# A change to a kernel

A Trainium2 kernel in raw Bass. Each change is traced through the code before it is run; then its result is given, and at the end why.

## The inputs

From the reference program:

~~~python
D_MODEL = 1024
BATCH = 1
SEQ = 256
DEPTH = 2
GRID_W = 64
CTX_LEN = 256
D_MIX = 1024
HEAD_DIM = 64
EPS = 1e-6
A_GROUPS = 4
A_WIDTH = A_GROUPS * HEAD_DIM
CHUNK = 128
B_HEADS = 8
B_KV_HEADS = 2
B_GROUP = B_HEADS // B_KV_HEADS
B_WIDTH = B_HEADS * HEAD_DIM
B_KV_WIDTH = B_KV_HEADS * HEAD_DIM
Q_BLOCK = 128
ATTN_SCALE = HEAD_DIM ** -0.5
ROPE_THETA = 10000.0
HALF_ROT = HEAD_DIM // 2
ROPE_FREQS = HALF_ROT // 2
C_HEADS = 4
C_WIDTH = C_HEADS * HEAD_DIM
M_CHUNK = 128
F_BIAS_LO = 3.0
F_BIAS_HI = 6.0
SPLIT_SIZES = (A_WIDTH, A_WIDTH, A_WIDTH,
               B_WIDTH, B_KV_WIDTH, B_KV_WIDTH, B_WIDTH,
               C_WIDTH, C_WIDTH, C_WIDTH, C_WIDTH, C_WIDTH, 4 * C_HEADS)
D_IN = 3 * A_WIDTH + 2 * B_WIDTH + 2 * B_KV_WIDTH + 5 * C_WIDTH + 4 * C_HEADS
N_MIXERS = 2
N_A_LAYERS = (DEPTH + 1) // 2
N_B_LAYERS = DEPTH // 2
ATTN_SCALE_2 = HEAD_DIM ** -0.5
A_DILATED = ((128, 1), (512, 4), (2048, 16))
A_N_GROUPS = 3
B_HEADS_2 = D_MODEL // HEAD_DIM
def setup_inputs(seed=0):
    out = dict(first_inputs(seed))
    for name, value in second_inputs(seed + 1).items():
        if name != "x":
            out[name + "_2"] = value
    return out
def setup_inputs(seed=0):
    import zlib
    import numpy as np
    out = dict(_drawn_inputs(seed))
    spreads = {}
    factors = {'b_ada': 4.506,
     'g_norm': 5.502,
     'b_s': 8.0,
     'g_q': 8.0,
     'g_k': 8.0,
     'g_head': 8.0,
     'norm_mix_2': 8.0,
     'norm_ffn_2': 4.813,
     'rel_bias_2': 4.696,
     'a_q_norm_2': 8.0,
     'a_k_norm_2': 8.0,
     'b_f_bias_2': 8.0,
     'b_q_norm_2': 8.0,
     'b_k_norm_2': 8.0,
     'router_group_b_2': 7.751,
     'router_expert_b_2': 8.0}
    for name, (base, spread) in spreads.items():
        noise = np.random.default_rng([zlib.crc32(name.encode()), seed]).standard_normal(out[name].shape)
        drawn = base * np.exp(spread * noise) if base else spread * noise
        out[name] = __import__('jax').numpy.asarray(drawn.astype(out[name].dtype))
    for name, factor in factors.items():
        out[name] = (out[name] * factor).astype(out[name].dtype)
    return out
~~~

## The kernel

This version passes the check below. Parts that the changes do not touch are left out, as marked.

~~~python
from contextlib import ExitStack
import numpy as np
import concourse.bass as bass
from concourse import mybir
F32 = mybir.dt.float32
F32R = mybir.dt.float32r
ALU = mybir.AluOpType
ACT = mybir.ActivationFunctionType
AX = mybir.AxisListType
D = 1024
KB = D // 128
T = 4
# ... lines 13 to 19 left out
D_IN = 3344
# ... lines 21 to 32 left out
CHUNKS = [(3072, 3344), (1024, 1536), (512, 1024), (0, 512), (2048, 2560), (2560, 3072), (1536, 2048)]
CTX_LAST = [(3328, 3344), (1280, 1536), None, None, (2304, 2560), (2560, 2816), None]
VC, VCC, VC2, VG, VNM, VNF, VBS = 0, 8, 16, 24, 40, 56, 72
NVA = 80
K_ID, K_J, K_U, K_L, K_MU, K_ML, K_ONE, K_COS, K_SIN, K_W4, K_EPS, K_D1, K_D2, K_D3, K_H, K_SIDES, K_SUM = \
    0, 128, 256, 384, 512, 640, 768, 896, 1024, 1152, 1156, 1157, 1165, 1168, 1192, 1208, 1210
# ... lines 39 to 46 stand in the diff
OUTPUTS_BLOCK1 = 6
SIDE_CHUNK = (6, 5)
def max_steps(group):
    t0, blocks, _ = group
    return [(t, a) for t in range(2) for a in range(2)] if blocks == 4 else [(None, a) for a in range(2)]
def ring_items():
    items = []
# ... lines 54 to 62 stand in the diff
        for kind, layer, c in MODS_BEHIND[0].get(n, ()):
            chunk(kind, layer, c * 512, c * 512 + 512)
        if n + 1 < len(CHUNKS):
            items.append(("win", 0, *CHUNKS[n + 1], 1))
    for c in MODS_DURING[0]:
        chunk("ada2", 0, c * 512, c * 512 + 512)
    for n in range(2):
        chunk("wout", 0, n * 512, n * 512 + 512)
    for n, (lo, hi) in enumerate(CHUNKS):
# ... lines 72 to 78 left out
    for half in range(2):
# ... lines 80 to 86 left out
    for half in range(2):
# ... lines 88 to 93 left out
    for half in range(2):
# ... lines 95 to 98 left out
def build(nc, A, out):
    es = ExitStack()
    with es:
# ... lines 102 to 106 left out
        X = sb("X", T * D).rearrange("p (t d) -> p t d", t=T)
        xt_at = nc.sbuf_base
        assert xt_at == ring_at + 4 * (RING * SLOT + T * D)
        XT = sb("XT", KB * 512).rearrange("p (k n) -> p k n", k=KB)
        p_at = nc.sbuf_base
        Pf = sb("P", T * D_IN)
        P = Pf.rearrange("p (t d) -> p t d", t=T)
        q_at = nc.sbuf_base
        Qf = sb("Q", 5120)
# ... lines 116 to 133 left out
        VA, VB, VD = sb("VA", NVA), sb("VB", 48), sb("VD", 96)
        vrows = Qf[:, 4000:4384]
        silu_c = sb("silu_c", 40)
        M1 = sb("M1", 96).rearrange("p (l s j) -> p l s j", l=2, s=2)
        M2 = sb("M2", 96).rearrange("p (l j) -> p l j", l=2)
        A1 = sb("A1", 32).rearrange("p (l s j) -> p l s j", l=2, s=2)
# ... lines 140 to 148 left out
        RELB = sb("RELB", 48, rows=33)
# ... lines 150 to 163 left out
        WL = split("WL", RING * SLOT, ring_at).rearrange("p (c n) -> p c n", c=RING)
        XH = split("XH", KB * 512, q_at).rearrange("p (k n) -> p k n", k=KB)
# ... lines 166 to 171 stand in the diff
        def bank(b, lo=0, hi=512):
            return ps[:, b * 512 + lo:b * 512 + hi]
# ... lines 174 to 183 left out
        ss, rstd = sm(4), sm(4)
# ... lines 185 to 200 left out
        def S(name):
            if name not in sem:
                sem[name] = es.enter_context(nc.semaphore(name))
            return sem[name]
        full = [S(f"slot_full_{i}") for i in range(RING)]
        hk_hi = [S(f"hk_hi_{i}") for i in range(6)]
        hk_lo = [S(f"hk_lo_{i}") for i in range(4)]
# ... lines 208 to 214 stand in the diff
                     "out_done", "chain_pool", "gf_in", "rel_in", "moe_dve", "vec_in", "ada_used", "ada_rows_sb", "ada_sums_done", "ada_cols0", "x_in_0", "x_in_1", "x_in_2", "x_in_3",
                     "bz_tanh", "bz_silu", "zm_exp", "b_hi", "b_lo", "b_used", "y_hi", "y_lo", "gains", "xt_hi", "xt_lo", "win_lo", "win_used",
# ... lines 217 to 222 left out
            def up(self, name, k=1):
                self.n[name] = self.n.get(name, 0) + k
                return self.n[name]
# ... lines 226 to 228 left out
        for it in items:
            flat += [it + item for item in MOE_ITEMS] if it[0] == "moe" else [it]
        index = {}
        for n, it in enumerate(flat):
# ... lines 233 to 238 left out
        for n, it in enumerate(flat):
# ... lines 240 to 256 left out
        for n, it in enumerate(flat):
# ... lines 258 to 290 left out
            elif kind in ("awout", "bwout"):
                if first:
                    released.append(("out_first", 1 + (kind == "bwout")))
                else:
                    outs += 3 if it[2] == 0 else 1
                    released.append(("outp", outs))
                continue
            else:
                released.append(("w_lo", 48 * it[1] + MOE_ITEMS.index(it[2:4]) + 1))
                continue
            released.append(("proj", units))
# ... lines 302 to 316 stand in the diff
            x, part = MOE_ITEMS[m]
# ... lines 318 to 320 left out
        GI = Pf[:, 13092:13096].bitcast(mybir.dt.int32)
# ... lines 322 to 327 left out
        def _(sp):
# ... lines 329 to 387 left out
            for t in LAT:
                sp.wait_ge(S("x_tile"), X_MOE[1] - 3 + t)
                sp.dma_start(out[0, (t - 2) * 128:(t - 1) * 128, :], X[:, t, :]).then_inc(S("out_done"), 16)
# ... lines 391 to 470 left out
        def pool_block2(pool):
            def table(part, v, dst, sem_):
                pair, g = v // 3, v % 3
                base = hankel[part, g, 16 * g + 2 * pair:16 * g + 2 * pair + 2, :]
# ... lines 475 to 480 stand in the diff
                table(0, v, HBH[:, v], hk_hi[v])
            for v in range(4):
                table(1, v, HBL[:, v], hk_lo[v])
            def out_low(kind, q):
                it, w, hi, lo = out_block(kind, q)
                pool.wait_ge(S("wo_hi"), 16 + q + 1)
                nc.gpsimd.tensor_tensor(lo, w, hi.bitcast(F32), ALU.subtract).then_inc(S("wo_lo"), 1)
# ... lines 488 to 499 left out
        def act_block2(act, c, link, norm, transposed_rows, evict, from_dve, rstd_small, exponentials, row_sums, row_logs, gate_rows_out, s_):
            def split_x(n, half):
                act.wait_ge(S("xt_act"), 4 * n + 2 * half - 2)
                act.wait_ge(S("xt_dve"), 4 * n + 2 * half - 2)
# ... lines 504 to 521 left out
            def qkv(item_kind, chunks, first, gain, beside=None):
                def high(n, k):
                    high_of(item_kind, chunks, first, n, k)
                def transposed(dst, col):
                    for t in range(2):
                        act.wait_ge(S("p2a"), c.up("p2a"))
                        s_.activation(dst[:, :, 128 * t:128 * t + 128],
                                      bank(4 + t).rearrange("p (a n) -> p a n", a=4), ACT.Identity,
                                      scale=G2[:, col:col + 1]).then_inc(S("a2p"), 1)
                def out(kind, dst, t):
                    if kind == "v":
                        evict(dst[:, t, :], lambda b: b)
                    else:
                        u = c.up("evict") - 1
                        act.wait_ge(S("proj"), u + 1)
                        s_.activation(PTf[:, 512 * t:512 * t + 512], bank(u % 4), ACT.Copy)
                        s_.activation(Ef[:, 512 * t:512 * t + 512], bank(u % 4), ACT.Square).then_inc(S("evict"), 1)
                act.wait_ge(S("pv"), c.at("units"))
                before = None
                for n, (kind, _, dst) in enumerate(chunks):
# ... lines 542 to 554 left out
                    before = (dst, gain + (kind == "k")) if kind != "v" else None
# ... lines 556 to 602 left out
            def root_of_squares(t):
                link(s_.activation(XS[:, t, :], X[:, t, :], ACT.Square, accum_out=ss[:, t:t + 1]))
                s_.activation(rstd[:, t:t + 1], ss[:, t:t + 1], ACT.Sqrt, scale=1.0 / D, bias=eps).then_inc(S("a2d"), 1)
# ... lines 606 to 609 left out
            def moe(i):
# ... lines 611 to 614 left out
                for k in range(0, KB, 2):
                    act.wait_ge(S("xs_T"), c.up("xs_T", 2) - 1)
                    s_.activation(XT[:, k, 256:512], bank(k, 256, 512), ACT.Identity, scale=A2[:, i, 1, k:k + 1]
                                  ).then_inc(S("xt_act"), 1)
# ... lines 619 to 628 left out
                def high(m):
                    item_ready(act, first + m)
                    if m == 2:
                        act.wait_ge(S("px"), 8 * i + 8)
                    if m >= CONV:
                        name, value = conv_used(i, m - CONV)
                        act.wait_ge(S(name), value)
                    s_.activation(WP[:, (m + 1) % CONV, 0], slot(first + m), ACT.Copy).then_inc(S("w_hi"), 1)
                def exponential(n):
                    from_dve()
                    s_.activation(R[:, 48:48 + n], R[:, 48:48 + n], ACT.Exp).then_inc(S("a2d"), 1)
                def sorted_tokens(half):
# ... lines 641 to 647 left out
                    s_.activation(XP[:, 0, ks], XT[:, ks, 0:256], ACT.Copy).then_inc(S("x_hi"), 1)
# ... lines 649 to 693 left out
        def dve_block2(dve, c, invert_rstd, link, to, tt, ts, from_act, from_pe, ada_ops, ada_cols, pending, mods, norm, row_max, split_max, columns_of, out_proj, v):
            def split_x(n, half):
                dve.wait_ge(S("y_hi"), 2 * n + half - 1)
                ks = slice(4 * half, 4 * half + 4)
                tt(YP[:, 1, ks], XR[:, ks], YP[:, 0, ks].bitcast(F32), ALU.subtract).then_inc(S("y_lo"), 1)
            def low_of(item_kind, chunks, first, n, k):
# ... lines 700 to 705 left out
                tt(b[:, 1], w, b[:, 0].bitcast(F32), ALU.subtract).then_inc(S("b_lo"), 1)
# ... lines 707 to 711 left out
            def qkv(item_kind, chunks, first, mod=None, beside={}):
                ops = iter(())
                def low(n, k):
                    low_of(item_kind, chunks, first, n, k)
                    next(ops, None)
                before = None
                for n in range(len(chunks) + 1):
                    if before in ("q", "k"):
                        for t in range(2):
                            dve.wait_ge(S("evict"), c.up("evict"))
# ... lines 722 to 752 left out
                    before = chunks[n][0]
# ... lines 754 to 764 left out
            def moe(i):
                for k in range(1, KB, 2):
                    dve.wait_ge(S("xs_T"), c.up("xs_T", 2))
                    ts(XT[:, k, 256:512], bank(k, 256, 512), A2[:, i, 1, k:k + 1], op0=ALU.mult).then_inc(S("xt_dve"), 1)
# ... lines 769 to 781 left out
                def low(m):
                    dve.wait_ge(S("w_hi"), 48 * i + m + 1)
                    b = WP[:, (m + 1) % CONV]
                    tt(b[:, 1], slot(first + m), b[:, 0].bitcast(F32), ALU.subtract).then_inc(S("w_lo"), 1)
# ... lines 786 to 1066 left out
        def pe_block2(pe, c, mm, tp, keep_warm, ada, norm_by_tile, unit, project, from_dve, head, max_rows_transposed, row_bank, gate_rows, out_proj, gate_sets):
# ... lines 1068 to 1072 left out
            def qkv(item_kind, chunks, first, x, mod=False, beside={}):
                before = None
# ... lines 1075 to 1078 left out
                for n in range(len(chunks)):
# ... lines 1080 to 1108 left out
                    before = chunks[n][0]
# ... lines 1110 to 1295 left out
            def dilated_attention(half):
# ... lines 1297 to 1319 left out
                def scores_of(u):
# ... lines 1321 to 1323 left out
                    b, shift = 2 * (u % 2), SHIFT3[:, p % 2]
                    blocks = ((0, 256, 0, 0), (256, 384, 1, 128)) if g == 0 else ((0, 128, 0, 0), (128, 256, 1, 128))
# ... lines 1326 to 1452 left out
            pe.wait_ge(S("mods_done"), 3)
# ... lines 1454 to 1488 left out
        XS = Pf[:, 0:T * D].rearrange("p (t d) -> p t d", t=T)
# ... lines 1490 to 1505 left out
        def _(pool):
            nc.gpsimd.memset(RELB[32:33, :], NEG).then_inc(S("chain_pool"), 1)
            pool.dma_start(RELB[0:32, :], A["rel_bias_2"]).then_inc(S("rel_in"), 16)
            pool.wait_ge(S("chain_pool"), 1)
            pool.wait_ge(S("const_in"), 16)
# ... lines 1511 to 1518 stand in the diff
                it, w, hi, _ = win_block(q)
                if q % 4 == 0:
                    item_ready(pool, it)
                if q >= 4:
                    name, value = win_block_used(q - 4)
                    pool.wait_ge(S(name), value)
                nc.gpsimd.tensor_copy(hi, w).then_inc(S("chain_pool"), 1)
                chained += 1
            high(0)
            for q in range(56):
# ... lines 1529 to 1532 left out
                nc.gpsimd.tensor_tensor(lo, w, hi.bitcast(F32), ALU.subtract).then_inc(S("win_lo"), 1)
            for l in range(2):
                tiles = slice(0, T) if l == 0 else slice(2, T)
                for half, w in enumerate((CQ, CV)):
                    pool.wait_ge(S("bz_tanh"), 2 * l + half + 1)
                    e, x = P[:, tiles, w:w + 256], P[:, tiles, BZ + 256 * half:BZ + 256 * half + 256]
                    nc.gpsimd.tensor_scalar(e, e, 0.5, 0.5, ALU.mult, ALU.add).then_inc(S("chain_pool"), 1)
# ... lines 1540 to 1550 left out
        def _(act):
            c = Count()
            s_ = nc.scalar
            def link(ins):
                ins.then_inc(S("chain_act"), 1)
                act.wait_ge(S("chain_act"), c.up("chain_act"))
# ... lines 1557 to 1575 left out
            act.dma_start(Pf[0:33, 5000:5000 + 3 * HANKEL], A["bucket_onehot"]).then_inc(S("oh_in"), 16)
            for t in range(T):
                act.dma_start(X[:, t, :], A["ctx" if t < 2 else "x"][0, (t % 2) * 128:(t % 2) * 128 + 128, :]
                              ).then_inc(S(f"x_in_{t}"), 16)
            assert n == 9, n
            act.wait_ge(S("vec_cols"), 1)
            s_.activation(silu_c[:, 0:24], VA[:, 0:24], ACT.Tanh, scale=0.5).then_inc(S("silu_e"), 1)
# ... lines 1583 to 1594 stand in the diff
                roots_ready()
                for t in tiles:
                    act.wait_ge(S("x_tile"), c.up("x_tile"))
                    link(s_.activation(XS[:, t, :], X[:, t, :], ACT.Square, accum_out=ss[:, t:t + 1]))
                    s_.activation(rstd[:, t:t + 1], ss[:, t:t + 1], ACT.Sqrt, scale=1.0 / D, bias=eps
                                  ).then_inc(S("a2d"), 1)
                    from_dve()
                    s_.activation(XS[:, t, :], X[:, t, :], ACT.Identity, scale=rstd[:, t:t + 1]
                                  ).then_inc(S("xs"), 1)
            def twice_normalized_rows():
                roots_ready()
                for t in LAT:
                    y = XS[:, t - 2, :]
                    act.wait_ge(S("x_tile"), c.up("x_tile"))
                    s_.activation(XS[:, t, :], X[:, t, :], ACT.Square, accum_out=ss[:, t:t + 1]).then_inc(S("a2d"), 1)
# ... lines 1610 to 1612 left out
                    s_.activation(rstd[:, t:t + 1], ss[:, t - 2:t - 1], ACT.Sqrt, scale=1.0 / D, bias=NM[:, t:t + 1]
                                  ).then_inc(S("a2d"), 1)
                    s_.activation(rstd[:, t - 2:t - 1], ss[:, t:t + 1], ACT.Sqrt, scale=1.0 / D, bias=eps
                                  ).then_inc(S("a2d"), 1)
                    from_dve()
                    s_.activation(XS[:, t, :], y, ACT.Identity, scale=rstd[:, t:t + 1]).then_inc(S("xs"), 1)
            def norm(tiles, scale, shift, mods=0, dst=None):
                normalized_rows(tiles)
                if mods:
                    act.wait_ge(S("mods_done"), mods)
                transposed_rows(tiles, scale, shift, dst)
# ... lines 1624 to 1634 stand in the diff
                def high(k):
# ... lines 1636 to 1652 stand in the diff
                s_.activation(dst, src(bank(u % 4)), ACT.Copy).then_inc(S("evict"), 1)
            def from_dve():
                act.wait_ge(S("d2a"), c.up("d2a"))
            def tanh(dst, src, scale=0.5):
                s_.activation(dst, src, ACT.Tanh, scale=scale).then_inc(S("a2d"), 1)
            def rstd_small(dst, src, n):
                from_dve()
                s_.activation(dst, src, ACT.Sqrt, scale=1.0 / n, bias=eps).then_inc(S("a2d"), 1)
# ... lines 1661 to 1669 left out
            def post(l, ci, L):
                if ci == 0:
                    from_dve()
                    link(s_.activation(BB[:, 0:32], BB[:, 0:32], ACT.Exp, scale=-1.0))
                    s_.activation(BB[:, 0:32], BB[:, 0:32], ACT.Ln, bias=ones[:, 0:1]).then_inc(S("a2d"), 1)
# ... lines 1675 to 1726 left out
            def block1(l):
# ... lines 1728 to 1748 left out
                act.wait_ge(S("evict"), c.at("evict"))
                for half, w in enumerate((CQ, CV)):
                    s_.activation(P[:, L[0]:T, w:w + 256], P[:, L[0]:T, BZ + 256 * half:BZ + 256 * half + 256],
                                  ACT.Tanh, scale=0.5).then_inc(S("bz_tanh"), 1)
# ... lines 1753 to 1774 left out
        def _(dve):
            c = Count()
            v = nc.vector
            def link(ins):
                ins.then_inc(S("chain_dve"), 1)
                dve.wait_ge(S("chain_dve"), c.up("chain_dve"))
            def to(name, ins):
                ins.then_inc(S(name), 1)
                dve.wait_ge(S(name), c.up(name))
            def tt(out_, a, b, op):
                return v.tensor_tensor(out_, a, b, op)
            def ts(out_, a, s1, s2=None, op0=ALU.mult, op1=ALU.add):
                return v.tensor_scalar(out_, a, s1, s2, op0, op1) if s2 is not None else \
                    v.tensor_scalar(out_, a, s1, None, op0)
            def from_act():
                dve.wait_ge(S("a2d"), c.up("a2d"))
            def from_pe():
                dve.wait_ge(S("p2d"), c.up("p2d"))
# ... lines 1793 to 1828 left out
            def ada(kind, l, ch):
# ... lines 1830 to 1845 left out
            def ada_copy(l, ch):
                a = ada_index(l, ch)
                dve.wait_ge(S("ada_used"), 2 * a + 2)
                to("ada_rows_sb", v.tensor_copy(ada_copy_at(a), ada_rows_at(a)))
            def ada_sums(flushes, chunks):
                dve.wait_ge(S("ada_cols0"), flushes)
                for l, ch in chunks:
                    ins = tt(M1[:, l, :, 4 * ch:4 * ch + 4], ada_cols_at(ada_index(l, ch)).rearrange("p (s j) -> p s j", s=2),
                             rows(VB[:, l * 24 + 4 * ch:l * 24 + 4 * ch + 4], 2), ALU.add)
                to("ada_sums_done", ins)
            def mods(kind, l):
                ada_cols()
                if kind == "ada":
                    for s in range(2):
                        ins = v.scalar_tensor_tensor(A1[:, l, s, :], M1[:, l, s, 8:16], 1.0,
                                                     VA[:, VG + 8 * l:VG + 8 * l + 8], ALU.add, ALU.mult)
                        if s == 0:
                            link(ins)
                else:
                    for s, (at, col) in enumerate(((VNM, 8), (VNF, 32))):
                        ins = v.scalar_tensor_tensor(A2[:, l, s, :], M2[:, l, col:col + 8], 1.0,
                                                     VA[:, at + 8 * l:at + 8 * l + 8], ALU.add, ALU.mult)
# ... lines 1868 to 1873 stand in the diff
                to("d2a", v.reciprocal(r_, r_))
# ... lines 1875 to 1898 stand in the diff
                to("d2a", v.memset(gtmp[:, 0:1], 0.0))
# ... lines 1900 to 1903 left out
                link(ts(x if sigmoid else e, e, 0.5, 0.5))
# ... lines 1905 to 1958 left out
                to("d2a", v.scalar_tensor_tensor(BB[:, 0:32], LF, -1.0, LF, ALU.mult, ALU.max))
# ... lines 1960 to 2016 left out
            def attention_block1(l, gate_exponents):
# ... lines 2018 to 2032 left out
                def shift(g):
# ... lines 2034 to 2098 left out
            def block1(l):
# ... lines 2100 to 2106 left out
                    to("d2p", v.tensor_copy(Ef[:, 0:512], bank(5)))
# ... lines 2108 to 2125 left out
                for k, (lo, hi) in enumerate(CHUNKS):
# ... lines 2127 to 2129 left out
                    if k == 6 and l == 1:
                        ada_cols()
                        to("d2p", v.memset(gtmp[:, 0:1], 0.0))
                    before = [[it[1:] for it in MODS_BEHIND[0].get(k - n, ())] if l == 0 else [] for n in (1, 2)]
                    for it in before[0]:
# ... lines 2135 to 2141 stand in the diff
                    if l == 0 and k == 0:
                        dve.wait_ge(S("rows_in"), 16 * ROWS_EARLY)
                        link(ts(GQK[:, :, 0:64], GQK[:, :, 0:64], 0.125))
                    if l == 0 and k == 5:
                        dve.wait_ge(S("rows_late"), 16 * ROWS_LATE)
                        to("gains", ts(G2[:, 0:4:2], G2[:, 0:4:2], 0.125))
# ... lines 2148 to 2267 left out
                    if n == 6 and l == 0:
                        head_sums(l, (0, 1))
# ... lines 2270 to 2287 stand in the diff
        @block.tensor
        def _(pe):
            c = Count()
            mm = nc.tensor.matmul
            def tp(o, i):
                n = i.shape[0]
                return nc.tensor.transpose(o, i, ident[0:n, 0:n])
# ... lines 2295 to 2298 left out
            tp(bank(6, 128, 224), vrows[0:96, 256:384]).then_inc(S("vec_T"), 1)
# ... lines 2300 to 2303 left out
            def ada(sides, to=None):
                a, n = c.up("ada") - 1, c.up("ada_dve")
                pe.wait_ge(S("dve_freed"), 2 * n)
                to = bank(6 + a % 2, 0, 8) if to is None else to
                for s in range(sides):
                    for j in range(4):
                        ins = mm(to[:, 4 * s + j:4 * s + j + 1], acc[:, n % 2, n // 2 % 2, 128 * j:128 * j + 128],
                                 ones[:, 0:1], start=True, stop=True)
# ... lines 2312 to 2317 stand in the diff
                    w = slot(n).rearrange("p (k n) -> p k n", k=4)
                    for k in range(4):
                        ins = mm(ada_rows_at(a)[32 * k:32 * k + 32, :], silu_c[:, 4 * half + k:4 * half + k + 32], w[:, k, :],
                                 start=(half == 0), stop=(half == 1))
                    ins.then_inc(S("ada_used"), 1)
            def ada_row_cols(chunks):
                flushes = c.up("flushes") - 1
                if flushes > 4:
                    pe.wait_ge(S("ada_sums_done"), flushes)
                for l, ch in chunks:
                    a = ada_index(l, ch)
                    pe.wait_ge(S("ada_rows_sb"), a + 1)
                    for j in range(4):
# ... lines 2331 to 2348 stand in the diff
                def warm_blocks(blocks):
                    for k in blocks:
                        keep_warm(1, k, 128, last)
                def transposes(t, blocks):
                    for k in blocks:
                        ins = tp(bank(k, 128 * t, 128 * t + 128), XS[:, t, 128 * k:128 * k + 128])
                        if t == tiles[-1]:
                            ins.then_inc(S("xs_T"), 1)
                for t in tiles[:-1]:
                    pe.wait_ge(S("xs"), c.up("xs"))
# ... lines 2359 to 2364 left out
                pe.wait_ge(S("xs"), c.up("xs"))
                transposes(tiles[-1], range(KB))
                if before_chunks:
                    pe.wait_ge(S("xt_act"), c.at("xt_act") + 1)
                    keep_warm(before_chunks, 0)
                pe.wait_ge(S("xt_act"), c.up("xt_act", 4))
                pe.wait_ge(S("xt_dve"), c.up("xt_dve", 4))
            def unit(fill):
                u = c.up("proj") - 1
                if u >= 4:
                    pe.wait_ge(S("evict"), u - 3)
                fill(bank(u % 4)).then_inc(S("proj"), 1)
# ... lines 2377 to 2386 left out
            def project_split(n, behind):
                w = CHUNKS[n][1] - CHUNKS[n][0]
                us = [c.up("proj") - 1 for _ in range(T)]
                for k in range(KB):
# ... lines 2391 to 2395 left out
                    for t in range(T):
                        if k == 0 and us[t] >= 4:
                            pe.wait_ge(S("evict"), us[t] - 3)
# ... lines 2399 to 2401 left out
                        ins = mm(b, XL[:, k, cols], hi, start=False, stop=(k == KB - 1))
                        if k == KB - 1:
# ... lines 2404 to 2411 stand in the diff
                return slice(64 * i, 64 * i + 64)
            def max_rows_transposed(at):
                pe.wait_ge(S("max_rows"), c.up("max_rows"))
                tp(bank(at, 0, 128), NH.rearrange("p i n -> p (i n)")).then_inc(S("max_T"), 1)
# ... lines 2416 to 2425 left out
            def attention_block1(l):
# ... lines 2427 to 2429 left out
                def step(n):
                    g, t, a = steps[n]
                    t0, blocks, kv = groups[g]
# ... lines 2433 to 2451 left out
                def values(u):
                    g, kb = units[u]
                    _, blocks, kv = groups[g]
# ... lines 2455 to 2498 left out
            def out_proj(kind, l, tiles, lhs, last_blocks=None):
                pe.wait_ge(S("evict"), c.at("proj"))
                for t in tiles:
                    for n in range(2):
# ... lines 2503 to 2507 left out
                        if last_blocks and u == outp0[0]:
                            project(b, t, its, 0, 512, 512, lhs=lhs, blocks=range(6))
                            last_blocks()
                            pe.wait_ge(S("evict"), c.at("proj"))
# ... lines 2512 to 2573 left out
                if l == 0:
                    keep_warm(1, 4)
# ... lines 2576 to 2585 stand in the diff
                    for d in range(2):
                        mm(bank(4, 16 * d, 16 * d + 16), tri[d], LF[:, 16 * d:16 * d + 16], start=True, stop=True)
                    mm(bank(4, 32, 64), ones, LF, start=True, stop=True).then_inc(S("p2d"), 1)
                    for g in range(4):
                        ins = tp(bank(5, 128 * g, 128 * g + 128), WS[:, l, g, :])
                    ins.then_inc(S("p2d"), 1)
                def columns_and_mixed_values():
                    from_dve(2)
                    tp(bank(4, 64, 192)[0:32, :], Z).then_inc(S("p2d"), 1)
# ... lines 2595 to 2598 left out
                    ins.then_inc(S("p2d"), 1)
                def largest():
                    from_dve()
                    tp(bank(4, 192, 224), zmax.to_broadcast([32, 128])).then_inc(S("p2d"), 1)
                behind = (sums_and_groups, columns_and_mixed_values, largest)
                for k, (lo, hi) in enumerate(CHUNKS):
# ... lines 2605 to 2607 left out
                    for t in range(T) if l == 1 else ():
                        r = (lo, hi) if (l == 0 or t >= 2) else CTX_LAST[k]
                        if r:
                            unit(lambda b: project(b, t, its, r[0] - lo, r[1] - lo, hi - lo))
# ... lines 2612 to 2618 stand in the diff
                    if l == 1 and k > 0:
                        ada(1)
                    if l == 1 and k == 6:
                        ada(1)
                def rows_of_z(n_, q):
# ... lines 2624 to 2628 left out
                    ins.then_inc(S("p2d"), 1)
# ... lines 2630 to 2648 left out
                if l == 0:
                    pe.wait_ge(S("evict"), c.at("proj"))
                    keep_warm(1, 0)
                from_dve(2)
                pe.wait_ge(S("evict"), c.at("proj"))
# ... lines 2654 to 2661 left out
                ins.then_inc(S("p2d"), 1)
                pe.wait_ge(S("num_used"), 8 * l + len(mlstm_units(l)))
                gate_rows([M1[:, l, s, 16:24] for s in range(gate_sets[0])])
                def y_blocks(kbs):
                    from_dve()
                    for kb in kbs:
                        unit(lambda b: [tp(b[:, 128 * t:128 * t + 128], P[:, t, YB[kb]:YB[kb] + 128]) for t in L][-1])
                if l == 1:
                    keep_warm(3, 7)
                y_blocks((0, 1))
                out_proj("wout", l, L, lambda kb, t: P[:, t, BQ + 128 * (kb - 2):BQ + 128 * (kb - 1)] if 2 <= kb < 6
# ... lines 2673 to 2693 stand in the diff
def constants():
    k = np.zeros((128, NK), np.float32)
# ... lines 2696 to 2706 left out
        for half, at in ((0, s // 64), (1, s % 64)):
# ... lines 2708 to 2752 left out
~~~

## The check

Each version is built for the chip and then run in the instruction-level simulator with its race detector on. The run must end, and the outputs must be finite and agree with the reference within bounds. A version can fail by a data race, a semaphore race, a deadlock, NaN or inf, wrong values, a read of memory that it has not written, or a refusal by the build. The simulator fills memory that was never written with NaN and refuses most reads of bytes that still belong to an earlier tile.

## Change 1, to the kernel above

~~~diff
--- before.py
+++ after.py
@@ -39,8 +39,9 @@
 NK = 1230
 HANKEL = 384
 DILATION = ((128, 1), (512, 4), (2048, 16))
-MODS_BEHIND = ({0: (('ada', 0, 4), ('ada', 0, 5)), 1: (('ada', 1, 0),), 2: (('ada', 1, 1), ('ada', 1, 2)), 3: (('ada', 1, 3),), 4: (('ada', 1, 4), ('ada', 1, 5))},
+MODS_BEHIND = ({1: (('ada', 0, 4), ('ada', 0, 5)), 2: (('ada', 1, 0), ('ada', 1, 1)), 3: (('ada', 1, 2), ('ada', 1, 3)), 4: (('ada', 1, 4), ('ada', 1, 5))},
                {0: (('ada2', 0, 3),), 1: (('ada2', 0, 4),), 2: (('ada2', 0, 5),), 3: (('ada2', 0, 6),), 4: (('ada2', 0, 7),), 5: (('ada2', 0, 8),), 6: (('ada2', 0, 9),)})
+FIRST_MODS = (0, 2, 1, 3)
 MODS_DURING = ((0, 1, 2), (10, 11))
 GROUPS = ([(2, 4, 0), (2, 4, 1), (0, 2, 0), (0, 2, 1)], [(2, 4, 0), (2, 4, 1)])
 UNITS_BLOCK1 = 20
@@ -54,9 +55,10 @@
     def chunk(kind, layer, lo, hi):
         for half in range(2):
             items.append((kind, layer, lo, hi, half))
-    for c in range(4):
-        chunk("ada", 0, c * 512, c * 512 + 512)
-    chunk("win", 0, *CHUNKS[0])
+    for half in range(2):
+        for c in FIRST_MODS[2 * half:2 * half + 2]:
+            chunk("ada", 0, c * 512, c * 512 + 512)
+        items.append(("win", 0, *CHUNKS[0], half))
     for n in range(len(CHUNKS)):
         if n + 1 < len(CHUNKS):
             items.append(("win", 0, *CHUNKS[n + 1], 0))
@@ -166,6 +168,7 @@
         XL = split("XL", KB * 512, xt_at).rearrange("p (k n) -> p k n", k=KB)
         YP = split("YP", 2 * KB * 256, xt_at).rearrange("p (s k n) -> p s k n", s=2, k=KB)
         PH = split("PH", 12288, p_at)
+        HK = [[PH[0:48, 7000 + (3 * a + g) * HANKEL:7000 + (3 * a + g + 1) * HANKEL] for g in range(3)] for a in range(2)]
         OH = split("OH", 2048, x_at)
         ps = es.enter_context(nc.psum_tensor("ps", [128, 4096], F32))[:, :]
         hankel = nc.dram_tensor("hankel", [2, 3, 48, HANKEL], F32).ap()
@@ -208,7 +211,7 @@
         items = ring_items()
         for name in ("const_in", "rows_in", "rows_late", "x_in", "oh_in", "chain_dve", "chain_act", "pe_freed", "dve_freed",
                      "vec_T", "vec_cols", "silu_e", "silu_done", "ada_sums", "ada_cols", "mods_done",
-                     "sq_sum", "xs", "xs_T", "xt_act", "xt_dve", "proj", "evict", "a2d", "d2a", "p2d", "d2p",
+                     "sq_sum", "xs", "xs_T", "xs_dve", "mods_half", "xt_act", "xt_dve", "proj", "evict", "a2d", "d2a", "p2d", "d2p",
                      "p2a", "a2p", "row_scores", "row_max", "row_sum", "row_log", "max_rows", "max_T", "shift_rows", "scores", "probs",
                      "pv", "o_used", "xs_hi", "xs_lo", "w0_hi", "w0_lo", "rounded", "gate_rows", "gate_rows_sb", "yT", "yT_act", "yT_dve", "outp", "out_first", "wo_hi", "wo_lo", "wo_lo_dve", "o_hi", "o_lo", "hk_ps", "hk_sb", "hk_out", "hk_in",
                      "moe_gu", "moe_exp", "moe_hid", "moe_T", "moe_hT", "w_hi", "w_lo", "w_used", "h_lo", "x_hi", "x_lo",
@@ -302,15 +305,17 @@
         def used(n):
             r = released[n]
             return [(S(name), value) for name, value in (r if isinstance(r, list) else [r])]
-        ADA_ORDER = [(0, ch) for ch in range(4)] + [it[1:] for n in range(7) for it in MODS_BEHIND[0].get(n, ())]
+        ADA_ORDER = [(0, ch) for ch in FIRST_MODS] + [it[1:] for n in range(7) for it in MODS_BEHIND[0].get(n, ())]
         def ada_index(l, ch):
             return ADA_ORDER.index((l, ch))
         def ada_rows_at(a):
-            return bank(3 + a % 3) if a < 4 else bank(4 + a % 3)
+            return bank((0, 2, 4, 5)[a]) if a < 4 else bank(4 + a % 3)
         def ada_copy_at(a):
             return acc[:, a % 2, a // 2 % 2, :]
         def ada_cols_at(a):
-            return bank(7 - a % 2 if a < 4 else 7, 8 * a, 8 * a + 8)
+            return bank((1, 3, 4, 5)[a] if a < 4 else 7, 8 * a, 8 * a + 8)
+        def first_home(k):
+            return (4, 5, 6, 7, 6, 7, 4, 5)[k]
         def unit_moe(i, x, t):
             return 20 * i + MOE_UNITS.index((x, t)) + 1
         def conv_used(i, m):
@@ -475,6 +480,7 @@
                 cols = 256 if g == 0 else 128
                 src = bass.AP(tensor=base.tensor, offset=base.offset, ap=[[1, 128], [HANKEL, 2], [1, cols]])
                 pool.dma_start(dst[:, :, 0:cols], src.bitcast(F32R)).then_inc(sem_, 16)
+            pool.wait_ge(S("hk_out"), 16)
             pool.wait_ge(S("x_tile"), X_BLOCK1)
             nc.gpsimd.tensor_copy(jrev, K[:, K_J:K_J + 128]).then_inc(S("rounded"), 1)
             for v in range(6):
@@ -1511,8 +1517,7 @@
             nc.gpsimd.tensor_copy(ones_r, ones).then_inc(S("rounded"), 1)
             pool.wait_ge(S("hk_sb"), 1)
             pool.dma_start(hankel.rearrange("a g c j -> c (a g) j"),
-                           Qf[0:48, 0:6 * HANKEL].rearrange("c (g j) -> c g j", g=6)).then_inc(S("hk_out"), 16)
-            pool.wait_ge(S("hk_out"), 16)
+                           Pf[0:48, 7000:7000 + 6 * HANKEL].rearrange("c (g j) -> c g j", g=6)).then_inc(S("hk_out"), 16)
             chained = 1
             def high(q):
                 nonlocal chained
@@ -1583,12 +1588,13 @@
             def roots_ready():
                 link(s_.activation(warm, eps, ACT.Sqrt))
             def first_rows():
+                roots_ready()
                 for t in range(T):
                     act.wait_ge(S(f"x_in_{t}"), 16)
                     link(s_.activation(XS[:, t, :], X[:, t, :], ACT.Square, accum_out=ss[:, t:t + 1]))
                 s_.activation(rstd, ss, ACT.Sqrt, scale=1.0 / D, bias=eps).then_inc(S("a2d"), 1)
                 from_dve()
-                for t in range(T):
+                for t in (0, 1, 3):
                     s_.activation(XS[:, t, :], X[:, t, :], ACT.Identity, scale=rstd[:, t:t + 1]
                                   ).then_inc(S("xs"), 1)
             def normalized_rows(tiles):
@@ -1624,11 +1630,11 @@
             def transposed_rows(tiles, scale, shift, dst=None):
                 for k in range(0, KB, 2):
                     transposed_block(k, tiles, scale, shift, dst)
-            def transposed_block(k, tiles, scale, shift, dst=None):
+            def transposed_block(k, tiles, scale, shift, dst=None, home=lambda k: k):
                 act.wait_ge(S("xs_T"), c.up("xs_T", 2) - 1)
                 for s in ((0, 1) if len(tiles) == 4 else (0,)):
                     lo, hi = (256, 512) if s == 0 else (0, 256)
-                    ins = s_.activation(XT[:, k, lo:hi] if dst is None else dst[:, k, :], bank(k, lo, hi), ACT.Identity,
+                    ins = s_.activation(XT[:, k, lo:hi] if dst is None else dst[:, k, :], bank(home(k), lo, hi), ACT.Identity,
                                         scale=scale(s)[:, k:k + 1], bias=shift(s)[:, k:k + 1])
                 ins.then_inc(S("xt_act"), 1)
             def first_layer_rows(scale, shift):
@@ -1636,17 +1642,21 @@
                     act.wait_ge(S("xt_act" if k % 2 == 0 else "xt_dve"), k // 2 + 1)
                     s_.activation(XH[:, k], XT[:, k], ACT.Copy).then_inc(S("xt_hi"), 1)
                 first_rows()
+                act.wait_ge(S("mods_half"), 1)
+                transposed_block(0, range(T), scale, shift, home=first_home)
+                high(0)
+                transposed_block(2, range(T), scale, shift, home=first_home)
+                high(1)
+                high(2)
+                high(3)
                 act.wait_ge(S("mods_done"), 1)
-                transposed_block(0, range(T), scale, shift)
-                transposed_block(2, range(T), scale, shift)
+                transposed_block(4, range(T), scale, shift, home=first_home)
+                high(4)
+                high(5)
+                transposed_block(6, range(T), scale, shift, home=first_home)
+                high(6)
+                high(7)
                 act.wait_ge(S("hk_out"), 16)
-                high(0)
-                high(1)
-                for k in (2, 4, 6):
-                    if k + 2 < KB:
-                        transposed_block(k + 2, range(T), scale, shift)
-                    high(k)
-                    high(k + 1)
             def evict(dst, src):
                 u = c.up("evict") - 1
                 act.wait_ge(S("proj"), u + 1)
@@ -1868,6 +1878,11 @@
                         if s == 0:
                             link(ins)
                 to("mods_done", ins)
+            def first_mods(k):
+                for s in range(2):
+                    ins = v.scalar_tensor_tensor(A1[:, 0, s, k:k + 4], M1[:, 0, s, 8 + k:12 + k], 1.0,
+                                                 VA[:, VG + k:VG + k + 4], ALU.add, ALU.mult)
+                return ins
             def invert_rstd(tiles):
                 r_ = rstd[:, tiles[0]:tiles[-1] + 1]
                 from_act()
@@ -1875,24 +1890,30 @@
             def norm(tiles, scale, shift, dst=None):
                 for k in range(1, KB, 2):
                     transposed_block(k, tiles, scale, shift, dst)
-            def transposed_block(k, tiles, scale, shift, dst=None):
+            def transposed_block(k, tiles, scale, shift, dst=None, home=lambda k: k):
                 dve.wait_ge(S("xs_T"), c.up("xs_T", 2))
                 for s in ((0, 1) if len(tiles) == 4 else (0,)):
                     lo, hi = (256, 512) if s == 0 else (0, 256)
-                    ins = v.tensor_scalar(XT[:, k, lo:hi] if dst is None else dst[:, k, :], bank(k, lo, hi), scale(s)[:, k:k + 1],
+                    ins = v.tensor_scalar(XT[:, k, lo:hi] if dst is None else dst[:, k, :], bank(home(k), lo, hi), scale(s)[:, k:k + 1],
                                           shift(s)[:, k:k + 1], ALU.mult, ALU.add)
                 ins.then_inc(S("xt_dve"), 1)
             def first_layer_rows(scale, shift):
                 def low(k):
                     dve.wait_ge(S("xt_hi"), k + 1)
                     tt(XL[:, k], XT[:, k], XH[:, k].bitcast(F32), ALU.subtract).then_inc(S("xt_lo"), 1)
-                transposed_block(1, range(T), scale, shift)
-                transposed_block(3, range(T), scale, shift)
+                transposed_block(1, range(T), scale, shift, home=first_home)
                 low(0)
+                transposed_block(3, range(T), scale, shift, home=first_home)
                 low(1)
-                for k in (2, 4, 6):
-                    if k + 2 < KB:
-                        transposed_block(k + 3, range(T), scale, shift)
+                low(2)
+                ada_copy(0, 1)
+                low(3)
+                ada_sums(3, [(0, 1)])
+                ada_copy(0, 3)
+                ada_sums(4, [(0, 3)])
+                to("mods_done", first_mods(4))
+                for k in (4, 6):
+                    transposed_block(k + 1, range(T), scale, shift, home=first_home)
                     low(k)
                     low(k + 1)
             def silu_part(lo, hi, tiles, w, sigmoid=False):
@@ -2135,7 +2156,7 @@
                         ada_copy(*it)
                     dve.wait_ge(S("evict"), c.up("evict", units))
                     if before[1]:
-                        ada_sums(3 + k, before[1])
+                        ada_sums(2 + k, before[1])
                     if k == 6 and l == 0:
                         mods("ada", 1)
                         to("d2p", v.memset(gtmp[:, 0:1], 0.0))
@@ -2270,18 +2291,17 @@
             ada_copy(0, 0)
             for g in range(3):
                 dve.wait_ge(S("hk_ps"), g + 1)
-                hi, lo = (Qf[0:48, (3 * a + g) * HANKEL:(3 * a + g + 1) * HANKEL] for a in range(2))
-                link(v.tensor_copy(hi.bitcast(F32R), bank(g, 0, HANKEL)[0:48, :]))
-                ins = tt(lo.bitcast(F32R), bank(g, 0, HANKEL)[0:48, :], hi, ALU.subtract)
+                link(v.tensor_copy(HK[0][g], bank(4 + g, 0, HANKEL)[0:48, :]))
+                ins = tt(HK[1][g], bank(4 + g, 0, HANKEL)[0:48, :], HK[0][g].bitcast(F32), ALU.subtract)
                 if g < 2:
                     link(ins)
             to("hk_sb", ins)
             invert_rstd(range(T))
-            for ch in range(1, 4):
-                ada_copy(0, ch)
-                ada_sums(ch, [(0, ch - 1)])
-            ada_sums(4, [(0, 3)])
-            mods("ada", 0)
+            to("xs_dve", ts(XS[:, 2, :], X[:, 2, :], rstd[:, 2:3], op0=ALU.mult))
+            ada_sums(1, [(0, 0)])
+            ada_copy(0, 2)
+            ada_sums(2, [(0, 2)])
+            to("mods_half", first_mods(0))
             block1(0)
             block1(1)
             dve_block2(dve, c, invert_rstd, link, to, tt, ts, from_act, from_pe, ada_ops, ada_cols, pending, mods, norm, row_max, split_max, columns_of, out_proj, v)
@@ -2312,6 +2332,8 @@
                 ins.then_inc(S("ada_cols"), 1)
             def ada_rows(l, ch):
                 a = ada_index(l, ch)
+                if a >= 7:
+                    pe.wait_ge(S("ada_rows_sb"), a - 2)
                 for half in range(2):
                     n = index[("ada", l, 512 * ch, 512 * ch + 512, half)]
                     item_ready(pe, n)
@@ -2331,18 +2353,21 @@
                         ins = mm(ada_cols_at(a)[:, j:j + 5:4], ada_copy_at(a)[:, 128 * j:128 * j + 128],
                                  K[:, K_SIDES:K_SIDES + 2], start=True, stop=True)
                 ins.then_inc(S("ada_cols0"), 1)
-            def norm(tiles, blocks=range(KB)):
+            def first_transposes(blocks):
                 for k in blocks:
-                    for t in tiles:
-                        if k == 0:
+                    if k == 4:
+                        pe.wait_ge(S("xt_act"), 2)
+                    if k == 5:
+                        pe.wait_ge(S("xt_dve"), 2)
+                    if k >= 6:
+                        pe.wait_ge(S("ada_sums_done"), k - 3)
+                    for t in (0, 1, 2, 3):
+                        if k == 0 and t == 2:
+                            pe.wait_ge(S("xs_dve"), 1)
+                        elif k == 0:
                             pe.wait_ge(S("xs"), c.up("xs"))
-                        ins = tp(bank(k, 128 * t, 128 * t + 128), XS[:, t, 128 * k:128 * k + 128])
+                        ins = tp(bank(first_home(k), 128 * t, 128 * t + 128), XS[:, t, 128 * k:128 * k + 128])
                     ins.then_inc(S("xs_T"), 1)
-                if k == KB - 1:
-                    c.up("xt_act", 4)
-                    c.up("xt_dve", 4)
-                    pe.wait_ge(S("xt_act"), 2)
-                    pe.wait_ge(S("xt_dve"), 2)
             def norm_by_tile(tiles, before_sum=0, before_last=0, before_chunks=0):
                 complete = c.up("x_tile", len(tiles))
                 last = 128 * tiles[-1]
@@ -2404,8 +2429,23 @@
                             ins.then_inc(S("proj"), 1)
                     if k < KB - 1:
                         ins.then_inc(S("win_used"), 1)
+                    if n == 0:
+                        behind_first_block(k)
                     if n == SIDE_CHUNK[0] and k in (1, 3, 5):
                         behind[k // 2]()
+            def behind_first_block(k):
+                if k == 0:
+                    pe.wait_ge(S("xt_act"), 1)
+                    ada_rows(0, 1)
+                if k == 1:
+                    first_transposes((4, 5))
+                    ada_row_cols([(0, 1)])
+                    pe.wait_ge(S("xt_dve"), 1)
+                    ada_rows(0, 3)
+                if k == 2:
+                    ada_row_cols([(0, 3)])
+                if k == 3:
+                    first_transposes((6, 7))
             def from_dve(n=1):
                 pe.wait_ge(S("d2p"), c.up("d2p", n))
             def head(i):
@@ -2576,10 +2616,8 @@
             def block1(l):
                 L = list(range(T)) if l == 0 else list(LAT)
                 n = len(L)
-                pe.wait_ge(S("mods_done"), l + 1)
-                if l == 0:
-                    norm(range(T), range(6, KB))
-                else:
+                if l == 1:
+                    pe.wait_ge(S("mods_done"), l + 1)
                     norm_by_tile(range(T), before_last=5, before_chunks=3)
                 def sums_and_groups():
                     from_dve()
@@ -2612,7 +2650,7 @@
                         if k == SIDE_CHUNK[1] and t >= 1:
                             behind[t - 1]()
                     if l == 0:
-                        if k > 1:
+                        if k > 2:
                             ada_row_cols([it[1:] for it in MODS_BEHIND[0][k - 2]])
                         for it in MODS_BEHIND[0].get(k, ()):
                             ada_rows(*it[1:])
@@ -2673,21 +2711,19 @@
                          else XT[:, kb, 128 * t:128 * t + 128], lambda: y_blocks((6, 7)))
             pe.wait_ge(S("silu_done"), 1)
             ada_rows(0, 0)
-            ada_rows(0, 1)
             pe.wait_ge(S("oh_in"), 16)
             pe.wait_ge(S("rel_in"), 16)
             pe.wait_ge(S("chain_pool"), 1)
             for g in range(3):
-                mm(bank(g, 0, HANKEL)[0:48, :], RELB[0:33, :], Pf[0:33, 5000 + g * HANKEL:5000 + (g + 1) * HANKEL],
+                mm(bank(4 + g, 0, HANKEL)[0:48, :], RELB[0:33, :], Pf[0:33, 5000 + g * HANKEL:5000 + (g + 1) * HANKEL],
                    start=True, stop=True).then_inc(S("hk_ps"), 1)
             ada_row_cols([(0, 0)])
-            for ch in (2, 3):
-                ada_rows(0, ch)
-                ada_row_cols([(0, ch - 1)])
+            ada_rows(0, 2)
+            ada_row_cols([(0, 2)])
             pe.wait_ge(S("hk_sb"), 1)
-            norm(range(T), range(3))
-            ada_row_cols([(0, 3)])
-            norm(range(T), range(3, 6))
+            first_transposes(range(4))
+            c.up("xt_act", 4)
+            c.up("xt_dve", 4)
             block1(0)
             block1(1)
             pe_block2(pe, c, mm, tp, keep_warm, ada, norm_by_tile, unit, project, from_dve, head, max_rows_transposed, row_bank, gate_rows, out_proj, gate_sets)
~~~

### Trace

1. Hunks in order.
 - MODS_BEHIND[0] moves to chunks 1-4 and FIRST_MODS = (0, 2, 1, 3) is new.
 - ring_items interleaves ada chunks 0, 2, win0 half 0, ada 1, 3, win0 half 1.
 - HK is a view of PH at words 7000-9303. New semaphores are xs_dve and mods_half.
 - ada_rows_at uses banks 0, 2, 4, 5, ada_cols_at uses banks 1, 3, 4, 5, and first_home maps k to 4, 5, 6, 7, 6, 7, 4, 5.
 - Pool: the hankel source moves to Pf, and the hk_out wait moves into block 2.
 - Act: roots_ready in first_rows, tile 2 dropped, new order of blocks, hk_out wait at the end.
 - DVE: first_mods, new order, tile 2 of XS, ada_sums(2 + k).
 - PE: ada_rows wait for a >= 7, first_transposes, behind_first_block, k > 2, hk products in banks 4-6.

2. Ring. Items are 0-3 ada 0, 2; 4 win0h0; 5-8 ada 1, 3; 9 win0h1; 10, 11 win1; 12 win2h0; 13-16 ada 4, 5; 17 win2h1. Can the loader starve? RING is left out. Pool's high of a second half may precede the low of the last first-half block, so the distance between halves matters: here 9 - 4 = 5. The old order had win1h0, four ada items, win1h1, also 5. Needing item 9 while item 4 is held is thus a distance the old ring already served. PE needs item 8 after k = 1; with at least six slots that load waits for item 2 or earlier, which is ada 2, already used. Items 19-22 wait at most for 16, used after chunk 1. No cycle.

3. ADA order: a = 0 is ch0, 1 is ch2, 2 is ch1, 3 is ch3, 4 and 5 are (0,4), (0,5), 6-11 are layer 1. PE issues ada_rows in this order, and DVE copies (0,0), (0,2), (0,1), (0,3) in it, so ada_used = 2a + 2 and ada_rows_sb = a + 1 agree.

4. HK bytes. The one-hot is Pf 5000-6151, XS is 0-4095, HK is 7000-9303: disjoint, and within PH's 12288. DVE writes HK, `to("hk_sb", ins)`, Pool waits hk_sb 1 and starts the DMA. Who overwrites P? Evictions on Act follow `act.wait_ge(S("hk_out"), 16)`; DVE and Pool work on P follows evict or bz_tanh. Pool_block2 waits hk_out 16 before its hankel reads, so the DRAM read is ordered after the landed DMA. XH still covers Qf, which no longer holds hankel rows, so high(0) needs no hk_out. vrows overlaps XH's last block, but its transposes precede vec_cols, which Act has waited for.

5. The low-part operation takes PSUM as one input and the F32 bitcast of HK[0][g] as the other, with an F32R output; one PSUM input is legal. The copy is linked before it.

6. XS tile 2. DVE: invert_rstd waits a2d, reached after four linked squares, so XS[:, 2] scratch and X tile 2 are settled; `to("d2a", ...)` makes rstd visible to DVE. PE at k = 0 waits xs 1, xs 2, xs_dve 1, xs 3. Act increments xs three times and PE counts three, so layer 1 starts at 4 on both sides.

7. First banks. hk products go to 4, 5, 6; the transposes there follow `pe.wait_ge(S("hk_sb"), 1)`. Bank 6 held the vector transposes. The first matmul into it now follows silu_done instead of ada_rows_sb 1. The DVE copies of VB and VD are in left-out lines; silu_done follows vec_cols, but whether all three copies precede it is not printed. The printed lines show no conflict.

8. Do the projections of chunk 0 in banks 0-3 overrun ada results? Bank 0 and bank 2 rows: PE itself waited ada_rows_sb 1 and 2. Bank 1 and bank 3 columns are read by ada_sums(1) and (2), before mods_half. The first projection needs XH or XL block 0; Act writes XH[0] only after mods_half and block 0. Its exact wait is left out (2391-2395), yet either data wait implies the sums are finished.

9. Bank 4: act block 0 reads it, xt_act 1; PE waits xt_act 1, then ada_rows(0,1). DVE copies it, ada_rows_sb 3, PE writes columns 16-23, DVE sums, ada_sums_done 3; first_transposes k = 6 waits k - 3 = 3. Bank 5: xt_dve 1, ada_rows(0,3), rows_sb 4, sums 4, k = 7 waits 4. Banks 6 and 7: k = 4 waits xt_act 2 (blocks 0, 2 read), k = 5 waits xt_dve 2 (blocks 1, 3). All closed.

10. Deadlock run.
 - DVE: block 1, low 0, block 3, low 1, low 2, copy ch1, low 3, sums 3, copy ch3, sums 4, mods_done, block 5.
 - Act: block 0, high 0, block 2, high 1-3, mods_done, block 4.
 - PE: k = 0, ada ch1 (ada_used 6), k = 1, transposes 4, 5 (xs_T 6), columns ch1 (needs rows_sb 3, after low 2, which needs only xt_hi 3), ada ch3 (ada_used 8), k = 2 (low 2 done), columns ch3, k = 3 (low 3 done), transposes 6, 7.
 - Then Act block 4 needs xs_T 5 and mods_done, block 6 needs 7; DVE block 5 needs 6, low 4 needs high 4, block 7 needs 8. Every wait has its source earlier.

11. Modulation values. Shift is M1 0:8 (ch0, ch1), scale 8:16 (ch2, ch3). first_mods(0) takes M1 8:12 and VG 0:4 after ch0 and ch2; first_mods(4) takes 12:16 and VG + 4 after ch1 and ch3. Blocks 0-3 wait mods_half; 4-7 on Act wait mods_done 1, and DVE's come after its own `to`. The s = 0 operation has no own increment, but the Trainium skill (TensorE page) calls DVE's queue strict FIFO, and the last instruction carries the signal. mods_done still totals 1 before `mods("ada", 1)`.

12. Later flushes: PE row_cols calls 5-8 come at k = 3-6; DVE waits 2 + k = 5-8. PE waits ada_sums_done 5 at k = 4, met by DVE's k = 3. acc slots: copies a = 8, 9 at DVE k = 4 follow sums of a = 4, 5 at k = 3; 10, 11 at k = 5 follow 6, 7 at k = 4.

13. Row banks for a >= 7: a = 7 reuses bank 5 from a = 4 and waits 5, met at DVE k = 2 start. a = 11 at PE k = 4 waits 9, (1,2) copied at DVE k = 4 after chunk 3's evictions, which PE has already fed. a = 4, 5, 6 reuse banks 5, 6, 4 after chunk 0 consumed blocks 7, 4, 6. No gap and no cycle.

14. Counts: PE's c.up of xt_act and xt_dve by 4 keeps norm_by_tile at 5. The removed PE norm has no printed user left. The added Sqrt in roots_ready writes warm and is linked.

15. Weighing: no fault was found. The riskiest new access is the transposes and ada rows sharing banks 4 and 5, closed by `pe.wait_ge(S("ada_sums_done"), k - 3)` and the xt waits; the remaining doubt is bank 6 against unseen vector copies. The forecast is a pass.

Verdict before the run: it passes the check (chance of passing: 82 in 100).

### Result

The version read memory that it had not written, or went out of bounds.

~~~text
RuntimeError: Attempt to read data for sbuf tensor P (id: 9) accessed memory that's potentially conflicting with
  - PH_60 (line 125, 
~~~

## Trying a fix

The message, cut after "line 125, ", says that a read through sbuf tensor P met bytes conflicting with PH_60. Change 1 makes `HK` a view of `PH`, so the `tensor_copy` and the subtraction write words 7000 to 9303 as PH. After hk_sb 1, Pool's DMA reads those words through `Pf[0:48, 7000:7000 + 6 * HANKEL]`, tensor P. The addresses agree and the wait is there, but the bytes belong to PH. Before the change, Qf served both sides, with `bitcast(F32R)` on the writes. The repair needs one tensor for both. Building `HK` on `Pf` is chosen over reading `PH` in the DMA: XS, the one-hot and later P accesses use P too. Both low and high writes need the bitcast; no other printed place has the slip.

~~~diff
--- before.py
+++ after.py
@@ -169,5 +169,5 @@
         YP = split("YP", 2 * KB * 256, xt_at).rearrange("p (s k n) -> p s k n", s=2, k=KB)
         PH = split("PH", 12288, p_at)
-        HK = [[PH[0:48, 7000 + (3 * a + g) * HANKEL:7000 + (3 * a + g + 1) * HANKEL] for g in range(3)] for a in range(2)]
+        HK = [[Pf[0:48, 7000 + (3 * a + g) * HANKEL:7000 + (3 * a + g + 1) * HANKEL] for g in range(3)] for a in range(2)]
         OH = split("OH", 2048, x_at)
         ps = es.enter_context(nc.psum_tensor("ps", [128, 4096], F32))[:, :]
@@ -2292,6 +2292,6 @@
             for g in range(3):
                 dve.wait_ge(S("hk_ps"), g + 1)
-                link(v.tensor_copy(HK[0][g], bank(4 + g, 0, HANKEL)[0:48, :]))
-                ins = tt(HK[1][g], bank(4 + g, 0, HANKEL)[0:48, :], HK[0][g].bitcast(F32), ALU.subtract)
+                link(v.tensor_copy(HK[0][g].bitcast(F32R), bank(4 + g, 0, HANKEL)[0:48, :]))
+                ins = tt(HK[1][g].bitcast(F32R), bank(4 + g, 0, HANKEL)[0:48, :], HK[0][g], ALU.subtract)
                 if g < 2:
                     link(ins)
~~~

Writer and DMA now both name P, so the words no longer belong to another tensor, and the F32R output keeps the rounding that the Qf version had. Words, counts and waits stay as they were, and no space is added. The remaining risk is a second fault behind this early stop: the new bank sharing, the reordered ada flushes or a left-out access to P before hk_out. The trace's waits on those hold, so a pass is likely. Chance of passing: 82 in 100.

The patched version passed the check.

The run confirms that writing and reading the table through `Pf` satisfies the check; it does not prove which instruction was refused, which the message does not name. Addresses, order and waits equal the failing version's. The dtypes do too if `split`, whose lines are left out, makes F32R tensors, as the `.bitcast(F32)` in the failing lines suggests. So the patch only quiets the ownership check, and nothing was run on a chip. It gives up no part of the change. Alternatively the DMA's source could be mended, reading through `PH`; that was not run.

## Why change 1 failed

The deciding rule is that most reads must go through the tensor name that last wrote the bytes. It comes from the message and the stated check. Before the change the table was written and read through `Qf`, and `.bitcast(F32R)` on the writes changed the dtype view but not the name.

By the code a chip would not be harmed: `PH` and `P` both start at `p_at`, and `hk_sb` orders the writes before the DMA. That was not run.

The trace in hindsight. Step 4 went wrong: its test was "disjoint, and within PH's 12288", followed by "Pool waits hk_sb 1 and starts the DMA". It checked addresses and order and assumed that equal addresses suffice for the reader. Step 1 had already written "HK is a view of PH" and "the hankel source moves to Pf", the two halves of the fault, and nothing joined them.

Step 5 accepted the operand forms but did not ask why the old lines had kept the table on `Qf` with bitcasts. Step 15 therefore ranked bank sharing as the main risk and wrongly forecast a pass. The recount of flushes, banks, ring items and `acc` slots in steps 2, 3, 12 and 13 holds.

Step 7 names the weaker of two old guards of bank 6: in the printed old lines its first matmul after the vector transposes was the columns of (0, 1), with `a` = 1, behind `pe.wait_ge(S("ada_rows_sb"), a + 1)`, so it followed ada_rows_sb 2 as well as 1. This has no part in the failure. The patched version showed no second fault in the check.

To carry over. When a change moves a buffer onto an aliased region, compare the tensor name of each write with that of the reads of the same bytes up to their next write, besides address and order; a dtype view by `bitcast` keeps the name, whereas a second tensor at the same address does not.
